# A change to a kernel

A Trainium2 kernel in Tile for eight cores. Each change is traced through the code before it is run; then its result is given, and at the end why.

## The inputs

From the reference program:

~~~python
D_MODEL = 1024
BATCH = 1
SEQ = 1024
DEPTH = 4
CTX_LEN = 256
GRID_W = 64
N_MIXERS = 3
WIDTH = D_MODEL
POOL_WINDOWS = (2, 4, 8, 16)
N_POOL_GROUPS = 4
POOL_GROUP = WIDTH // N_POOL_GROUPS
HEAD_DIM = 64
N_HEADS = WIDTH // HEAD_DIM
WIN_ROWS_MAX = 8
WIN_COLS = 16
CONV_WIDTH = 3
EPS = 1e-6
N_POOL_LAYERS = (DEPTH + 2) // 3
N_NA_LAYERS = (DEPTH + 1) // 3
N_CONV_LAYERS = DEPTH // 3
kernel_name = "hybrid_pool_natten_shortconv_dit"
_drawn_inputs = setup_float32
def setup_float32(seed: int = 0) -> dict:
    key = jax.random.key(0)
    ks = jax.random.split(key, 20)
    nrm = jax.random.normal
    d, w = D_MODEL, WIDTH
    return {
        "x": nrm(ks[0], (BATCH, SEQ, d), jnp.float32),
        "c": nrm(ks[1], (BATCH, d), jnp.float32),
        "ctx": nrm(ks[2], (BATCH, CTX_LEN, d), jnp.float32),
        "c_ctx": nrm(ks[3], (d,), jnp.float32),
        "norm_g": 1.0 + 0.02 * nrm(ks[4], (DEPTH, d), jnp.float32),
        "ada_w": 0.5 * d ** -0.5 * nrm(ks[5], (DEPTH, d, 3 * d), jnp.float32),
        "ada_b": 0.01 * nrm(ks[6], (DEPTH, 3 * d), jnp.float32),
        "pool_w_in": d ** -0.5 * nrm(ks[7], (N_POOL_LAYERS, d, 2 * w), jnp.float32),
        "pool_w_grp": POOL_GROUP ** -0.5 * nrm(ks[8], (N_POOL_LAYERS, N_POOL_GROUPS, POOL_GROUP, POOL_GROUP), jnp.float32),
        "pool_scale": 1.0 + 0.1 * nrm(ks[9], (N_POOL_LAYERS, w), jnp.float32),
        "pool_w_out": w ** -0.5 * nrm(ks[10], (N_POOL_LAYERS, w, d), jnp.float32),
        "na_w_in": d ** -0.5 * nrm(ks[11], (N_NA_LAYERS, d, 4 * w), jnp.float32),
        "na_rpb": 0.1 * nrm(ks[12], (N_NA_LAYERS, N_HEADS, 2 * WIN_ROWS_MAX - 1, 2 * WIN_COLS - 1), jnp.float32),
        "na_w_out": w ** -0.5 * nrm(ks[13], (N_NA_LAYERS, w, d), jnp.float32),
        "conv_w_in": d ** -0.5 * nrm(ks[14], (N_CONV_LAYERS, d, 4 * w), jnp.float32),
        "conv_dw": CONV_WIDTH ** -0.5 * nrm(ks[15], (N_CONV_LAYERS, CONV_WIDTH, w), jnp.float32),
        "conv_db": 0.01 * nrm(ks[16], (N_CONV_LAYERS, w), jnp.float32),
        "conv_w_out": w ** -0.5 * nrm(ks[17], (N_CONV_LAYERS, w, d), jnp.float32),
        "final_g": 1.0 + 0.02 * nrm(ks[18], (d,), jnp.float32),
    }
def setup_float32(seed=0):
    import zlib
    import numpy as np
    out = dict(_drawn_inputs(seed))
    spreads = {}
    factors = {'ctx': 2.981,
     'norm_g': 4.291,
     'ada_b': 3.778,
     'na_rpb': 8.0,
     'conv_db': 64.0,
     'final_g': 8.147}
    for name, (base, spread) in spreads.items():
        noise = np.random.default_rng([zlib.crc32(name.encode()), seed]).standard_normal(out[name].shape)
        drawn = base * np.exp(spread * noise) if base else spread * noise
        out[name] = __import__('jax').numpy.asarray(drawn.astype(out[name].dtype))
    for name, factor in factors.items():
        out[name] = (out[name] * factor).astype(out[name].dtype)
    return out
def setup_inputs():
    return {k: jnp.asarray(v).astype(jnp.bfloat16) for k, v in setup_float32(0).items()}
~~~

## The kernel

This version passes the check below. Parts that the changes do not touch are left out, as marked.

~~~python
import numpy as np
import ml_dtypes
import concourse.bass as bass
from concourse import mybir
from concourse.kernels.custom_comms.operand import get_peer_info
from concourse.libnrt import PhysicalAddress
BF = mybir.dt.bfloat16
H = mybir.dt.float16
F32 = mybir.dt.float32
ALU = mybir.AluOpType
ACTF = mybir.ActivationFunctionType
AX = mybir.AxisListType
GROUP = [list(range(8))]
EPS = 1e-6
WINDOWS = (2, 4, 8, 16)
NEG = -30000.0
def input_shard_spec():
    eight = ("core_a", "core_b", "hbm")
    return {
        "ada_w": (None, None, eight),
        "ada_b": (None, eight),
        "na_rpb": (None, eight, None, None),
    }
def _pool_tables(length, n):
# ... lines 25 to 27 left out
    for r in range(8):
        t0 = r * n
        for g, w in enumerate(WINDOWS):
            for o in range(n):
                t = t0 + o
                lo, hi = max(t - w // 2, 0), min(t + w // 2, length)
                for s in range(lo, hi):
                    v = 1.0 / (hi - lo)
# ... lines 36 to 43 left out
def _mask_tables():
    col = np.full((128, 4, 32), NEG, np.float32)
    row = np.full((128, 12), NEG, np.float32)
    starts = (0, 8, 24, 32)
    for p in range(128):
        ri, c = (p % 64) // 16, p % 16
        for cb in range(4):
            q = cb * 16 + c
            lo = min(max(q - 8, 0), 48) - starts[cb]
            col[p, cb, lo:lo + 16] = 0.0
        row[p, ri:ri + 8] = 0.0
    return col, row
def _side_start(r):
    return 32 * r - 8 * ((r + 7) // 8) - 8 * (r // 7)
def _perm():
    m = np.zeros((128, 128), np.float32)
    for p in range(128):
        h, ri, c = p // 64, (p % 64) // 16, p % 16
        m[h * 64 + (3 - ri) * 16 + (15 - c), p] = 1.0
    return m
def _bf(a):
    return np.ascontiguousarray(a).astype(ml_dtypes.bfloat16)
def _h(a):
    return np.ascontiguousarray(a).astype(np.float16)
def _logical_cores(node):
    found = [PhysicalAddress.from_phys(i, node_id=node) for i in range(128)]
    return {pa.to_logical(): pa for pa in found}
def kernel(tc, ins, outs):
# ... lines 72 to 103 left out
    with (
        tc.tile_pool(name="const", bufs=1) as cp,
        tc.tile_pool(name="wts", bufs=1) as wp,
        tc.tile_pool(name="acts", bufs=1) as ap_,
        tc.tile_pool(name="small", bufs=2) as sp,
        tc.tile_pool(name="dscr", bufs=1, space=bass.MemoryType.DRAM) as dp,
        tc.psum_pool(name="ps", bufs=2) as pp,
        tc.manual_schedule(engines={mybir.EngineType.PE, mybir.EngineType.Activation, mybir.EngineType.SP, mybir.EngineType.DVE, mybir.EngineType.Pool}),
    ):
        xin, cin = ins["x"][0], ins["ctx"][0]
        recent = []
        def wdma(dst, src, after=None):
            d = nc.sync.dma_start(out=dst, in_=src)
            sync = mybir.DependencyInfo(mybir.DependencyClass.Sync, mybir.DependencyReason.DATA)
            if len(recent) >= 5:
                tc.add_manual_dep(d.ins, recent[-5], sync, reason="bounded queue")
            if after is not None:
                tc.add_manual_dep(d.ins, after, sync, reason="behind the exchange")
            recent.append(d.ins.name)
        def load_ada(l, between=None, after=None):
            t = wp.tile([128, 8, 384], BF, name="ada", bufs=2)
            v = ins["ada_w"][l].rearrange("(k p) n -> p k n", p=128)
            for k in range(0, 8, 4):
                wdma(t[:, k:k + 4, :], v[:, k:k + 4, :], after)
                after = None
                if between is not None and k == 0:
                    between()
            return t
        ones = cp.tile([128, 128], H, name="ones")
        dve.memset(ones[:], 1.0)
        wz = ap_.tile([128, 512], BF, name="wz", tag="gs")
        dve.memset(wz[:], 0.0)
        hc0 = ap_.tile([128, 1024], BF, name="hc0", tag="hc")
        dve.memset(hc0[:], 0.0)
        ident = cp.tile([128, 128], H, name="ident")
        c_in = sp.tile([16, 128], BF, name="c_in", tag="p", bufs=6)
        ctan = sp.tile([128, 16], F32, name="ctan")
# ... lines 141 to 144 left out
        prm_a = sp.tile([44, 128], BF, name="prm_a", tag="p", bufs=6)
# ... lines 146 to 148 left out
        tabt = cp.tile([128, 864], H, name="tabt")
        nc.gpsimd.dma_start(out=tabt[:], in_=tab_d[bass.ds(p_pid * 128, 128), :])
        at_ = {}
        def own_index():
            p = nc.sync.partition_id()
            at_.update(own=p, next=(p + 1) % 8, prev=(p + 7) % 8, side=p * 32 - ((p + 7) // 8 + p // 7) * 8)
        ada0 = load_ada(0, own_index)
        sp_pid, s_next, s_prev = at_["own"], at_["next"], at_["prev"]
        xb = ap_.tile([128, 1024], BF, name="xb")
# ... lines 158 to 161 left out
        mhalf = cp.tile([128, 1], F32, name="mhalf")
        pool.memset(mhalf[:], -0.5)
        def load_half(src, src0, after=None, free=0):
            t = wp.tile([128, 8, 1024], BF, name="w16", bufs=4)
            v = src.rearrange("(k p) n -> p k n", p=128)
            for s in range(0, 1024, 512):
                for k in range(0, 8, 2):
                    wdma(t[:, k:k + 2, s:s + 512], v[:, k:k + 2, src0 + s:src0 + s + 512], after if free == 0 else None)
                    free -= 1
            return t
        def load_wout(src, after=None):
            t = wp.tile([128, 8, 1024], BF, name="wout", bufs=2)
            v = src.rearrange("(k p) n -> p k n", p=128)
            for k in range(8):
                wdma(t[:, k:k + 1, :], v[:, k:k + 1, :], after)
                after = None
            return t
        def load_grp(j):
            t = wp.tile([128, 4, 2, 256], BF, name="wgrp", bufs=1)
            for g in range(0, 4, 2):
                wdma(t[:, g:g + 2].rearrange("p g k n -> p (g k) n"), ins["pool_w_grp"][j, g:g + 2].rearrange("g (k p) n -> p (g k) n", p=128))
            return t
        w0u = load_half(ins["pool_w_in"][0], 0)
        w0g = load_half(ins["pool_w_in"][0], 1024)
        prm_b = sp.tile([48, 128], BF, name="prm_b", tag="p", bufs=6)
        cb_ = ap_.tile([32, 1024], BF, name="cb_")
        rdram = dp.tile([2, 512], BF, name="rdram")
        mflat = ap_.tile([128, 392], BF, name="mflat", tag="recvk")
        restt = ap_.tile([128, 268], H, name="restt", tag="tG")
# ... lines 191 to 206 left out
        def warm(n, src):
            ps = pp.tile([128, 512], F32, name="warm", tag="s2")
            for _ in range(n):
                pe.matmul(ps[:, 0:src.shape[1]], ones[:], src[:], start=True, stop=True)
        def condition():
            warm(6, wz)
            c_ps = pp.tile([128, 512], F32, name="mm")
            pe.matmul(c_ps[:, 0:16], c_in[:], ident[0:16, 0:16], start=True, stop=True)
            cpr = sp.tile([128, 16], F32, name="cpr")
            dve.tensor_copy(cpr[:], c_ps[:, 0:16])
            act.activation(ctan[:], cpr[:], ACTF.Tanh, scale=0.5)
            csl = sp.tile([128, 16], F32, name="csl")
            dve.scalar_tensor_tensor(csl[:], ctan[:], 1.0, cpr[:], op0=ALU.add, op1=ALU.mult)
            dve.tensor_scalar(cst[:].rearrange("p k w -> p w k"), csl[:].rearrange("p (w k) -> p w k", w=2), 0.5, None, op0=ALU.mult)
            warm(2, wz)
        cst = cp.tile([128, 8, 2], H, name="cst")
        prm = cp.tile([128, 92], F32, name="prm")
        hprm = cp.tile([128, 48], F32, name="hprm")
        def params(src, p0, p1):
            ps = pp.tile([128, 512], F32, name="pt")
            pe.matmul(ps[:, 0:p1 - p0], src[:], ident[0:p1 - p0, 0:p1 - p0], start=True, stop=True)
            dve.tensor_copy(prm[:, p0:p1], ps[:, 0:p1 - p0])
        def mod_part(l, wt, send, i, before_add=None):
            ps = pp.tile([128, 512], F32, name="pt")
            for t in range(3):
                for k in range(8):
                    pe.matmul(ps[:, 2 * t:2 * t + 2], wt[:, k, t * 128:(t + 1) * 128], cst[:, k, :], start=k == 0, stop=k == 7)
            if before_add is not None:
                before_add()
            dve.tensor_tensor(
                send[:, i * 6:(i + 1) * 6].rearrange("p (t w) -> p t w", w=2),
                ps[:, 0:6].rearrange("p (t w) -> p t w", w=2),
                prm[:, 32 + 3 * l:35 + 3 * l].unsqueeze(2).broadcast_to([128, 3, 2]),
                op=ALU.add,
            )
        def mod_share(layers, send):
            m = len(layers) * 6
            allm = sp.tile([128, 8, 18], F32, name="mall", tag=f"mall{layers[0]}", bufs=1)
            with tc.collective(replica_groups=GROUP, shared_outs=[allm[:, :, 0:m]], sems=1) as cc:
                inc = cc.remote_dma_broadcast_einops(allm[:, :, 0:m], send[:, 0:m], remote_sem=cc.sems[0], repeat="R p f -> S p R f")
                cc.wait_inc(cc.sems[0], inc, acquire=[allm[:, :, 0:m]])
            def take():
                out_ = {}
                for i, l in enumerate(layers):
                    md = cp.tile([128, 24, 2], F32, name=f"md{l}")
                    dve.tensor_copy(md[:].rearrange("p (R t) w -> p R (t w)", t=3), allm[:, :, i * 6:(i + 1) * 6])
                    out_[l] = {}
                    for w in range(2 if l < 2 else 1):
                        a = cp.tile([128, 8], F32, name=f"a{l}{w}")
                        dve.scalar_tensor_tensor(a[:], md[:, 8:16, w], 1.0, prm[:, 8 * l:8 * l + 8], op0=ALU.add, op1=ALU.mult)
                        out_[l][w] = (a, md[:, 0:8, w], md[:, 16:24, w])
                return out_
            return take
        def gate_eye(gcol):
            dg = sp.tile([128, 8, 128], H, name="dg", bufs=1)
            pool.tensor_tensor(dg[:], ident[:].unsqueeze(1).broadcast_to([128, 8, 128]), gcol.unsqueeze(2).broadcast_to([128, 8, 128]), op=ALU.mult)
            return dg
        def gate_row(l, w, gcol, dg=None):
            rows = 128 if w == 0 else 32
            dg = dg or gate_eye(gcol)
            gt = ap_.tile([rows, 1024], H, name=f"gate{l}{w}", tag=f"gate{l if w == 0 else 2}", bufs=1)
            gp = pp.tile([128, 1024], F32, name="s2")
            for hh in range(2):
                pe.matmul(gp[0:rows, hh * 512:(hh + 1) * 512], ones[:, 0:rows], dg[:, hh * 4:(hh + 1) * 4, :].rearrange("p a b -> p (a b)"), start=True, stop=True)
            act.copy(gt[:], gp[0:rows, :])
            return gt
        SEGS = ((0, 512), (512, 768), (768, 1024))
        def rms(src, rows, name, segs=((0, 1024),), aside=None):
            junk = sp.tile([128, 1024], BF, name="junk", bufs=1)
            ss = sp.tile([rows, 3], F32, name="ss" + name)
            r = sp.tile([rows, 1], F32, name="rs" + name)
            for i, (c0, c1) in enumerate(segs):
                act.activation(junk[0:rows, c0:c1], src[:, c0:c1], ACTF.Square, accum_out=ss[:, i:i + 1])
                if aside is not None:
                    aside(c0, c1)
            if len(segs) == 1:
                dve.tensor_scalar(ss[:, 0:1], ss[:, 0:1], 1024 * EPS, None, op0=ALU.add)
            else:
                dve.scalar_tensor_tensor(ss[:, 1:2], ss[:, 0:1], 1024 * EPS, ss[:, 1:2], op0=ALU.add, op1=ALU.add)
                dve.tensor_tensor(ss[:, 0:1], ss[:, 1:2], ss[:, 2:3], op=ALU.add)
            pool.tensor_tensor(r[:], ss[:, 0:1], mhalf[0:rows, :], op=ALU.pow)
            return r
        def exchange_edges(x, eb):
            sends = [(x[0:8, :], eb[0:8]), (x[120:128, :], eb[32:40])]
            with tc.collective(replica_groups=GROUP, shared_outs=[v for _, v in sends], sems=len(sends)) as cc:
                for (src, v), sm in zip(sends, cc.sems):
                    inc = cc.remote_dma_broadcast_einops(v, src, remote_sem=sm, repeat="R p f -> S p R f")
                    cc.wait_inc(sm, inc, acquire=[v])
        def take_edges(hc, eb):
            for off, slot in ((0, v_next), (32, v_prev)):
                dve.tensor_copy(hc[off:off + 8, :], eb[off:off + 8, bass.ds(slot, 1), :].rearrange("p a f -> p (a f)"))
        def ends(v, n):
            return bass.AP(v.tensor, v.offset, [list(v.ap[0]), [n, 4], [n - 8, 2], [1, 8]])
        def pool_layer(j, x, c, hc, mods, wu, wgt, wg, wo, eb=None, after_u=None, within_g=None, fold=None, fold_late=None):
            nt = 160 if c is not None else 128
            tx = ap_.tile([128, 640], H, name="tx", tag="tx")
            hw = 224 if c is not None else 64
            th_ = ap_.tile([128, hw], H, name="thx", tag="sendq" if c is not None else "thx")
            if c is not None:
                first_mods()
                take0 = mod_share([0], send0)
            rx = rms(x, 128, "x", ((0, 1024),) if c is not None else SEGS)
            if c is None:
# ... lines 310 to 312 left out
            if c is not None:
                rh = rms(hc, 128, "h")
                mods.update(take0()[0])
                (ac, bc, _) = mods[1]
                dve.tensor_scalar(th_[:], tabt[:, 640:640 + hw], rh[:], None, op0=ALU.mult)
                small_loads()
            (ax, bx, _) = mods[0]
            hD = ap_.tile([128, 8, 4, nt], H, name="hD", tag="big1")
            hI = ap_.tile([128, 8, nt], H, name="hI", tag="tA")
            mixed_in = ap_.tile([128, 8, nt], H, name="uD", tag="tB")
            gs = ap_.tile([128, 8, nt], H, name="gs")
            at = ap_.tile([128, 8, nt], H if j == 0 else BF, name="at")
            if c is None:
                xr = ap_.tile([128, 1024], H, name="xr", tag="xb")
# ... lines 327 to 330 left out
            def stage_i():
                for k in range(8):
                    ks = slice(k * 128, (k + 1) * 128)
                    t = pp.tile([128, 512], F32, name="ti", tag="pt" if k % 2 else "mm")
                    pe.matmul(t[:, 0:128], x[:, ks], tx[:, 512:640], start=True, stop=True, skip_group_check=True)
                    if k % 2 or c is not None:
                        dve.tensor_scalar(hI[:, k, 0:128], t[:, 0:128], ax[:, k:k + 1], bx[:, k:k + 1], op0=ALU.mult, op1=ALU.add)
                    else:
                        act.activation(hI[:, k, 0:128], t[:, 0:128], ACTF.Identity, bias=bx[:, k:k + 1], scale=ax[:, k:k + 1])
            def stage_d():
                for k in range(8):
                    ks = slice(k * 128, (k + 1) * 128)
                    t = pp.tile([128, 512], F32, name="td", tag="s2" if k % 2 else "pt" if c is None else "mm")
                    xd = t[:, 0:512].rearrange("p (g t) -> p g t", g=4)
                    pe.matmul(t[:, 0:512], x[:, ks], tx[:, 0:512], start=True, stop=False, skip_group_check=True)
                    if c is not None:
                        ti = pp.tile([128, 512], F32, name="ti", tag="pt")
# ... lines 348 to 356 left out
            def side_d(k):
                ks = slice(k * 128, (k + 1) * 128)
                tq = pp.tile([128, 512], F32, name="pt")
                pe.matmul(tq[:, 0:160], hc[:, ks], th_[:, 64:224], start=True, stop=True, skip_group_check=True)
                cd = tq[:, 0:128].rearrange("p (g t) -> p g t", g=4)
                dve.tensor_scalar(hD[:, k, :, 128:160], cd, ac[:, k:k + 1], None, op0=ALU.mult)
                dve.tensor_scalar(hI[:, k, 128:160], tq[:, 128:160], ac[:, k:k + 1], bc[:, k:k + 1], op0=ALU.mult, op1=ALU.add)
            def stage_u():
                for g in range(4):
                    ps = pp.tile([128, 512], F32, name="mm")
                    for e in range(2):
                        n = 2 * g + e
                        for k in range(8):
                            pe.matmul(ps[:, e * 128:(e + 1) * 128], wu[:, k, n * 128:(n + 1) * 128], hD[:, k, g, 0:128], start=k == 0, stop=k == 7)
                        if c is not None:
                            side_d(n)
                    act.copy(mixed_in[:, 2 * g:2 * g + 2, 0:128], ps[:, 0:256].rearrange("p (a t) -> p a t", a=2))
            def side_u():
                ps = pp.tile([128, 512], F32, name="mm")
                for n in range(8):
                    for k in range(8):
                        pe.matmul(ps[:, n * 32:(n + 1) * 32], wu[:, k, n * 128:(n + 1) * 128], hD[:, k, n // 2, 128:160], start=k == 0, stop=k == 7)
                act.copy(mixed_in[:, :, 128:160], ps[:, 0:256].rearrange("p (a t) -> p a t", a=8))
            def stage_g(within, groups=range(4), between=None):
                for g in groups:
                    within(g)
                    ps = pp.tile([128, 512], F32, name="mm")
# ... lines 384 to 389 left out
                    th = sp.tile([128, 2 * nt], F32, name="th")
                    act.activation(th[:], ps[:, 0:2 * nt], ACTF.Tanh, scale=0.5)
                    dve.scalar_tensor_tensor(gs[:, 2 * g:2 * g + 2, :].rearrange("p a t -> p (a t)"), th[:], 1.0, ps[:, 0:2 * nt], op0=ALU.add, op1=ALU.mult)
            def mix(g):
                ps2 = pp.tile([128, 512], F32, name="ym", tag="mm" if g % 2 else "pt")
                for e in range(2):
                    for cc_ in range(2):
                        pe.matmul(ps2[:, e * nt:(e + 1) * nt], wg[:, g, cc_, e * 128:(e + 1) * 128], mixed_in[:, 2 * g + cc_, :], start=cc_ == 0, stop=cc_ == 1)
                for e in range(2):
                    n = 2 * g + e
                    dve.scalar_tensor_tensor(at[:, n, :], ps2[:, e * nt:(e + 1) * nt], hprm[:, 8 * j + n:8 * j + n + 1], gs[:, n, :], op0=ALU.mult, op1=ALU.mult)
            def mix_out(wo, keep=None):
                y = [pp.tile([128, 512], F32, name="y", tag=tag) for tag in ("s2", "s2", "pt")]
                def part(ns, q):
                    (a, b) = SEGS[q]
                    for n in ns:
                        pe.matmul(y[q][:, 0:b - a], at[:, n, 0:128], wo[:, n, a:b], start=n == 0 and keep is None, stop=n == 7)
# ... lines 407 to 411 left out
                for q in range(3):
                    part(range(2), q)
                mix(3)
                for q in range(3):
                    part(range(2, 8), q)
                return y
            if c is None:
# ... lines 419 to 430 left out
        def out_proj(at, wo, late=False):
            parts = [pp.tile([128, 512], F32, name="y", tag=tag) for tag in ("s2", "mm", "pt")]
            every_n = range(8)
            order = [(0, range(6)), (1, range(6)), (2, range(2)), (0, (6, 7)), (1, (6, 7)), (2, range(2, 8))] if late else [(q, every_n) for q in range(3)]
            for q, ns in order:
                (a, b) = SEGS[q]
                for n in ns:
                    pe.matmul(parts[q][:, 0:b - a], at[:, n, 0:128], wo[:, n, a:b], start=n == 0, stop=n == 7)
            return parts
        def side_out(at, wo):
            y = pp.tile([128, 1024], F32, name="s2")
            for n in range(8):
                for k in range(8):
                    pe.matmul(y[:, n * 32:(n + 1) * 32], wo[:, k, n * 128:(n + 1) * 128], at[:, k, 128:160], start=k == 0, stop=k == 7)
            return y[:, 0:256].rearrange("p (k t) -> p k t", k=8)
        def residual(y, gate, src, rows, folded=()):
            xn_ = ap_.tile([rows, 1024], H, name=f"res{rows}", tag="resx" if rows == 128 else "tV", bufs=2 if rows == 128 else 1)
            for (a, b), ps in zip(SEGS, y):
                if (a, b) in folded:
                    dve.tensor_tensor(xn_[:, a:b], ps[0:rows, 0:b - a], src[:, a:b], op=ALU.add)
                    continue
                tmp = sp.tile([128, 512], H, name="rtmp")
                dve.tensor_tensor(tmp[0:rows, 0:b - a], ps[0:rows, 0:b - a], gate[:, a:b], op=ALU.mult)
                dve.tensor_tensor(xn_[:, a:b], tmp[0:rows, 0:b - a], src[:, a:b], op=ALU.add)
            return xn_
        def fold_gate(eng, wo, gate, ks, a, b):
            for k in ks:
                eng.tensor_tensor(wo[:, k, a:b], wo[:, k, a:b], gate[:, a:b], op=ALU.mult)
        mods0 = {}
        send0 = sp.tile([128, 18], F32, name="msend", bufs=2)
        def first_mods():
            condition()
            mod_part(0, ada0, send0, 0, lambda: params(prm_a, 0, 44))
            warm(5, wz)
            warm(1, xb[:, 0:512])
        sendm = sp.tile([128, 18], F32, name="msend", bufs=2)
        rmaskt = cp.tile([128, 12], H, name="rmaskt")
        joff = (8, 0, 0, -8)
        Tall = ap_.tile([128, 4, 28, 32], BF, name="Tall")
# ... lines 470 to 472 left out
        def after_u():
            params(prm_b, 44, 92)
            dve.tensor_scalar(hprm[:], prm[:, 44:92], 0.5, None, op0=ALU.mult)
            ps = pp.tile([128, 512], F32, name="pt")
            for k in range(8):
                pe.matmul(ps[:, k * 32:(k + 1) * 32], cb_[:, k * 128:(k + 1) * 128], ident[0:32, 0:32], start=True, stop=True)
            side["cT"] = ap_.tile([128, 8, 32], H, name="cT", tag="gate2")
            act.copy(side["cT"][:].rearrange("p k t -> p (k t)"), ps[:, 0:256])
        def bias_table():
            mps = pp.tile([128, 512], F32, name="pt")
            pe.matmul(mps[:, 0:392], restt[:, 0:128], mflat[:], start=True, stop=True)
            mtab = ap_.tile([128, 392], F32, name="mtab", tag="recvv")
# ... lines 485 to 487 left out
            for cb in range(4):
                def mview(i0, n):
                    o = 8 + joff[cb] + i0 * 31
                    m = mtab[:]
                    return bass.AP(m.tensor, m.offset + o, [list(m.ap[0]), [31, n], [1, 32]])
                cm = cmaskt[:, cb, :].unsqueeze(1).broadcast_to([128, 12, 32])
                pool.tensor_tensor(T1[:, cb], mview(0, 12), cm, op=ALU.add)
# ... lines 495 to 497 left out
        def within_g(g):
            if g == 1:
                gates0[0] = gate_row(0, 0, mods0[0][2])
            if g == 2:
                mod_part(1, ada1, sendm, 0)
                later.append(mod_share([1], sendm))
                bias_table()
        at, y = pool_layer(0, xb, cb_, hc0, mods0, w0u, w0g, g0, wo0, None, after_u, within_g)
        wq = load_half(ins["na_w_in"][0], 0)
        wk = load_half(ins["na_w_in"][0], 1024)
        wv = load_half(ins["na_w_in"][0], 2048)
        wg = load_half(ins["na_w_in"][0], 3072)
        x1 = residual(y, gates0[0], xb, 128)
        mods = {}
        def scaled_eye(r, rows, name):
            t = ap_.tile([rows, rows], H, name="se" + name, tag="tx" if rows == 128 else "thx")
            dve.tensor_scalar(t[:], tabt[0:rows, 512:512 + rows], r[:], None, op0=ALU.mult)
            return t
        hT = ap_.tile([128, 8, 160], H, name="hT")
        ex = scaled_eye(rms(x1, 128, "x", SEGS), 128, "x")
        yc = side_out(at, wo0)
        warm(6, x1[:, 0:512])
        mods.update(later[0]())
        def hidden(w, src, e, c0, n):
            (a, b, _) = mods[1][w]
            for k in range(8):
                ks = slice(k * 128, (k + 1) * 128)
                ps = pp.tile([128, 512], F32, name="pt" if k % 2 else "mm")
                pe.matmul(ps[:, 0:n], src[:, ks], e[:], start=True, stop=True)
                if k % 2:
                    dve.tensor_scalar(hT[:, k, c0:c0 + n], ps[:, 0:n], a[:, k:k + 1], b[:, k:k + 1], op0=ALU.mult, op1=ALU.add)
                else:
                    act.activation(hT[:, k, c0:c0 + n], ps[:, 0:n], ACTF.Identity, bias=b[:, k:k + 1], scale=a[:, k:k + 1])
        hidden(0, x1, ex, 0, 128)
        c1 = ap_.tile([128, 8, 32], H, name="c1", tag="tV")
        spread = lambda v: v.unsqueeze(2).broadcast_to([128, 8, 32])
        ctmp = sp.tile([128, 512], H, name="rtmp")
        ctv = ctmp[:, 0:256].rearrange("p (k t) -> p k t", k=8)
        dve.tensor_tensor(ctv, yc, spread(mods0[1][2]), op=ALU.mult)
        dve.tensor_tensor(c1[:], ctv, side["cT"][:], op=ALU.add)
        csq = sp.tile([128, 1024], BF, name="junk", bufs=1)
        act.activation(csq[:, 0:256], c1[:].rearrange("p k t -> p (k t)"), ACTF.Square)
        def proj(wt, nt, scale, send, hooks={}, late={}):
            for n in range(0, 8, 2):
                hooks.get(n, lambda: None)()
                ps = pp.tile([128, 512], F32, name="mm")
                for e in range(2):
                    for k in range(8):
                        pe.matmul(ps[:, e * nt:(e + 1) * nt], wt[:, k, (n + e) * 128:(n + e + 1) * 128], hT[:, k, 0:nt], start=k == 0, stop=k == 7)
                dst = send[:, n:n + 2, :].rearrange("p a t -> p (a t)")
                if (n // 2) % 2:
                    act.mul(dst, ps[:, 0:2 * nt], scale)
                else:
                    dve.tensor_scalar(dst, ps[:, 0:2 * nt], scale, None, op0=ALU.mult)
                late.get(n, lambda: None)()
        def to_heads(send, recv, cc, sem):
            inc = cc.remote_dma_broadcast_einops(recv[:], send[:], remote_sem=sem, rearrange="R p S f -> S p R f")
            cc.wait_inc(sem, inc, acquire=[recv[:]])
        cr = sp.tile([32, 2], F32, name="cr", bufs=1)
        crd = sp.tile([32, 32], H, name="crd", bufs=1)
        crow = {}
        def ctx_scale():
            ps = pp.tile([128, 512], F32, name="pt")
            for k in range(8):
                pe.matmul(ps[0:32, 0:1], csq[:, k * 32:(k + 1) * 32], ones[:, 0:1], start=k == 0, stop=k == 7)
            dve.tensor_scalar(cr[:, 0:1], ps[0:32, 0:1], 1024 * EPS, None, op0=ALU.add)
            pool.tensor_tensor(cr[:, 1:2], cr[:, 0:1], mhalf[0:32, :], op=ALU.pow)
            dve.tensor_scalar(crd[:], tabt[0:32, 512:544], cr[:, 1:2], None, op0=ALU.mult)
        def ctx_spread():
            crow[0] = pp.tile([128, 512], F32, name="pt")
            pe.matmul(crow[0][:, 0:32], ones[0:32, :], crd[:], start=True, stop=True)
        def hidden_ctx():
            (a, b, _) = mods[1][1]
            hc1 = hT[:, :, 128:160]
            dve.tensor_tensor(hc1, c1[:], crow[0][:, 0:32].unsqueeze(1).broadcast_to([128, 8, 32]), op=ALU.mult)
            dve.tensor_tensor(hc1, hc1, spread(a[:]), op=ALU.mult)
            dve.tensor_tensor(hc1, hc1, spread(b), op=ALU.add)
        QB = ap_.tile([128, 16, 128], H, name="QB", tag="big1")
        pool.memset(QB[:], 0.0)
        vT = ap_.tile([128, 8, 160], H, name="recvv")
        kT = ap_.tile([128, 8, 160], H, name="recvk")
        qT = ap_.tile([128, 8, 128], H, name="recvq")
        sv_ = ap_.tile([128, 8, 160], H, name="sendv", tag="tA")
        sk_ = ap_.tile([128, 8, 160], H, name="sendk", tag="tB")
        sq_ = ap_.tile([128, 8, 128], H, name="sendq")
        gs = ap_.tile([128, 8, 160], H, name="gs")
        th_ins = {}
        def gate_proj(n):
            ps = pp.tile([128, 512], F32, name="mm")
            for e in range(2):
                for k in range(8):
                    pe.matmul(ps[:, e * 128:(e + 1) * 128], wg[:, k, (n + e) * 128:(n + e + 1) * 128], hT[:, k, 0:128], start=k == 0, stop=k == 7)
            th = sp.tile([128, 256], F32, name="th4", tag="th")
            th_ins[n] = act.activation(th[:], ps[:, 0:256], ACTF.Tanh, scale=0.5)
            return lambda: dve.scalar_tensor_tensor(gs[:, n:n + 2, 0:128], th[:].rearrange("p (a t) -> p a t", a=2), 1.0, ps[:, 0:256].rearrange("p (a t) -> p a t", a=2), op0=ALU.add, op1=ALU.mult)
        def tok4(t, r0, nrow, c0, w):
            v = t[:, r0 // 2:(r0 + nrow) // 2, 0:128].rearrange("p r (s c) -> p r s c", s=2)
            return v[:, :, :, c0:c0 + w]
        starts = (0, 8, 24, 32)
        qrows = qT[:].rearrange("p r (s c) -> p (r s) c", s=2)
        def spread_q(h, eng):
            for rb in range(4):
                src = qrows[h * 64:(h + 1) * 64, rb * 4:(rb + 1) * 4, :].rearrange("p r (b c) -> p b r c", b=4)
                dst = QB[h * 64:(h + 1) * 64, rb * 4:(rb + 1) * 4, h * 64:(h + 1) * 64].rearrange("p b (r c) -> p b r c", r=4)
                eng.tensor_copy(dst, src)
        V = ap_.tile([128, 18, 128], H, name="V", tag="tV")
        vG = ap_.tile([128, 18, 128], H, name="vG", tag="tG")
        def regroup_v():
            for cb in range(4):
                (dve if cb < 3 else pool).tensor_copy(
                    vG[:, cb * 4:cb * 4 + 4, :].rearrange("p g (r c) -> p (g r) c", r=4).rearrange("p (a b) c -> p a b c", b=2),
                    tok4(vT, 0, 16, starts[cb], 32),
                )
            pool.tensor_copy(vG[:, 16:18, :].rearrange("p a (r c) -> p (a r) c", c=32), vT[:, :, 128:160])
        def values_ready(a0, a1):
            ps = pp.tile([128, 512], F32, name="mm")
            for a in range(a0, a1):
                pe.matmul(ps[:, (a - a0) * 128:(a - a0 + 1) * 128], vG[:, a, :], ident[:], start=True, stop=True)
            (act.copy if a0 % 8 == 0 else dve.tensor_copy)(V[:, a0:a1, :].rearrange("p a t -> p (a t)"), ps[:, 0:(a1 - a0) * 128])
        oT = ap_.tile([128, 16, 64], H, name="oT", tag="xb")
        tiles = []
        for rb in range(4):
            for cb in range(4):
                nr = 8 if rb in (0, 3) else 12
                tiles.append(dict(rb=rb, cb=cb, nr=nr, kr0=(0, 0, 4, 8)[rb], tab=(T0, T1, T1, T3)[rb], nl=nr // 4, lw=nr * 32, nch=nr // 4 + 2))
        def scores(d):
            rb, cb, lw = d["rb"], d["cb"], d["lw"]
            s = pp.tile([128, 1024], F32, name="s2")
            loc = s[:, 512 - lw:512]
            q = QB[:, rb * 4 + cb, :]
            pe.matmul(loc, ident[:], d["tab"][:, cb].rearrange("p r j -> p (r j)"), start=True, stop=False)
            pe.matmul(loc, q, tok4(kT, d["kr0"], d["nr"], starts[cb], 32), start=False, stop=True)
            pe.matmul(s[:, 512:768], q, kT[:, :, 128:160], start=True, stop=True)
            sv = s[:, 512 - lw:768]
            nm = sp.tile([128, 1], F32, name="nm", bufs=3)
            d["red"] = dve.tensor_reduce(nm[:], sv, axis=AX.X, op=ALU.max, negate=True)
            d["sv"], d["nm"] = sv, nm
        def weigh(d):
            lw, sv, nm = d["lw"], d["sv"], d["nm"]
            d["p"] = sp.tile([128, 640], H, name="p", bufs=6)
            d["sm"] = sp.tile([128, 1], F32, name="sm", bufs=6)
            return act.activation(d["p"][:, 0:lw + 256], sv, ACTF.Exp, bias=nm[:], accum_out=d["sm"][:])
        def normalise(d):
            rc_ = sp.tile([128, 1], F32, name="rc_", bufs=6)
            dve.reciprocal(rc_[:], d["sm"][:])
            p = d["p"][:, 0:d["lw"] + 256]
            pool.tensor_scalar(p, p, rc_[:], 0.5, op0=ALU.mult, op1=ALU.mult)
        def turn(d):
            pT = sp.tile([128, 5, 128], H, name="pT", bufs=3)
            pt = pp.tile([128, 1024], H, name="pt")
            n = d["nch"] * 128
            for c in range(d["nch"]):
                pe.transpose(pt[:, c * 128:(c + 1) * 128], d["p"][:, c * 128:(c + 1) * 128], ident[:])
            (act.copy if d["cb"] % 2 else dve.tensor_copy)(pT[:].rearrange("p a t -> p (a t)")[:, 0:n], pt[:, 0:n])
            d["pT"] = pT
        pair = {}
        def values(d):
            cb, nch, nl = d["cb"], d["nch"], d["nl"]
            if cb % 2 == 0:
                pair["o"] = pp.tile([128, 512], F32, name="mm")
            o = pair["o"][:, cb % 2 * 128:cb % 2 * 128 + 128]
            for c in range(nch):
                vt = V[:, cb * 4 + d["kr0"] // 4 + c, :] if c < nl else V[:, 16 + c - nl, :]
                pe.matmul(o, vt, d["pT"][:, c, :], start=c == 0, stop=c == nch - 1)
        def gather(d):
            rb, cb = d["rb"], d["cb"]
            if cb % 2 == 0:
                return
            for h in range(2):
                hs = slice(h * 64, (h + 1) * 64)
                src = pair["o"][hs, 0:256].rearrange("p (e q) -> p e q", e=2)[:, :, hs].rearrange("p e (r c) -> p r e c", r=4)
                dst = oT[hs, rb * 4:(rb + 1) * 4, (cb - 1) * 16:(cb + 1) * 16].rearrange("p r (e c) -> p r e c", e=2)
                dve.tensor_copy(dst, src)
        loads = {}
        def score(i):
            scores(tiles[i])
            weigh(tiles[i])
        with tc.collective(replica_groups=GROUP, shared_outs=[kT[:], qT[:]], sems=2) as cc:
            proj(wq, 128, 0.125, sq_, {2: ctx_scale, 4: lambda: (ctx_spread(), hidden_ctx())})
            dg1 = gate_eye(mods[1][0][2])
            to_heads(sq_, qT, cc, cc.sems[0])
            for cb in range(4):
                dve.tensor_tensor(T1[:, cb], T1[:, cb], rmaskt[:].unsqueeze(2).broadcast_to([128, 12, 32]), op=ALU.add)
            proj(wk, 160, 1.0, sk_)
            spread_q(1, pool)
            spread_q(0, dve)
            to_heads(sk_, kT, cc, cc.sems[1])
        with tc.collective(replica_groups=GROUP, shared_outs=[vT[:]], sems=1) as cc:
            gate1 = gate_row(1, 0, mods[1][0][2], dg1)
            proj(wv, 160, 1.0, sv_, late={4: lambda: scores(tiles[0])})
            to_heads(sv_, vT, cc, cc.sems[0])
            ex0 = weigh(tiles[0]).ins.name
        score(1)
        normalise(tiles[0])
        ada2, ada3 = load_ada(2, after=ex0), load_ada(3)
        wo1 = load_wout(ins["na_w_out"][0], ex0)
        part = gate_proj(0)
        score(2)
        part()
        normalise(tiles[1])
        regroup_v()
        part = gate_proj(2)
        score(3)
        part()
        normalise(tiles[2])
        LAG = 5
        for i in range(4, 17 + LAG):
            if LAG <= i < 16 + LAG:
                turn(tiles[i - LAG])
            if i < 16:
                score(i)
            if i == 4:
                values_ready(0, 4)
                values_ready(4, 8)
                values_ready(8, 12)
            if i == 5:
                values_ready(12, 16)
                values_ready(16, 18)
            if i > LAG:
                values(tiles[i - LAG - 1])
            if i <= 16:
                normalise(tiles[i - 1])
            if i > LAG:
                gather(tiles[i - LAG - 1])
            if i == 7:
                part()
            if i in (6, 16 + LAG):
                part = gate_proj(4 if i == 6 else 6)
            if i in (7, 8):
                mod_part(i - 5, (ada2, ada3)[i - 7], sendm, i - 7)
            if i == 9:
                take23 = mod_share([2, 3], sendm)
            if i == 17:
                fold_gate(pool, wo1, gate1, range(2), 512, 1024)
        part()
        mods.update(take23())
        cw = ins["conv_w_in"][0]
        wcg = load_half(cw, 3072)
        wcb = load_half(cw, 0)
        wcc = load_half(cw, 1024, th_ins[6].ins.name, 2)
        oA = ap_.tile([128, 8, 128], H, name="oA", tag="cb_")
        with tc.collective(replica_groups=GROUP, shared_outs=[oA[:]], sems=1) as cc:
            inc = cc.remote_dma_broadcast_einops(oA[:], oT[:].rearrange("p (s r) c -> p s (r c)", s=8), remote_sem=cc.sems[0], rearrange="R p S f -> S p R f")
            cc.wait_inc(cc.sems[0], inc, acquire=[oA[:]])
        fold_gate(pool, wo1, gate1, range(2, 4), 512, 1024)
        fold_gate(dve, wo1, gate1, range(4, 8), 512, 1024)
        at = ap_.tile([128, 8, 160], H, name="at")
        for n in range(0, 8, 4):
            got = dve.tensor_tensor(at[:, n:n + 4, 0:128], oA[:, n:n + 4, :], gs[:, n:n + 4, 0:128], op=ALU.mult)
        wcv = load_half(cw, 2048, got.ins.name)
        wo2 = load_wout(ins["conv_w_out"][0])
        wo3 = load_wout(ins["pool_w_out"][1])
        y = out_proj(at, wo1)
        x2 = residual(y, gate1, x1, 128, SEGS[1:])
        warm(8, x2[:, 0:512])
        ex = scaled_eye(rms(x2, 128, "x", SEGS), 128, "x")
        hT = ap_.tile([128, 8, 130], H, name="hT2", tag="hT")
        (a, b, _) = mods[2][0]
        for k in range(8):
            ks = slice(k * 128, (k + 1) * 128)
            ps = pp.tile([128, 512], F32, name="pt" if k % 2 else "mm")
            pe.matmul(ps[:, 0:128], x2[:, ks], ex[:], start=True, stop=True)
            if k % 2:
                dve.tensor_scalar(hT[:, k, 1:129], ps[:, 0:128], a[:, k:k + 1], b[:, k:k + 1], op0=ALU.mult, op1=ALU.add)
            else:
                act.activation(hT[:, k, 1:129], ps[:, 0:128], ACTF.Identity, bias=b[:, k:k + 1], scale=a[:, k:k + 1])
        es = sp.tile([128, 2, 8], H, name="es", bufs=1)
        dve.tensor_copy(es[:, 0, :], hT[:, :, 1])
        dve.tensor_copy(es[:, 1, :], hT[:, :, 128])
        eb = ap_.tile([128, 10, 16], H, name="eb")
        pool.memset(eb[:, 0, :], 0.0)
        pool.memset(eb[:, 9, :], 0.0)
        with tc.collective(replica_groups=GROUP, shared_outs=[eb[:, 1:9, :]], sems=1) as cc:
            inc = cc.remote_dma_broadcast_einops(eb[:, 1:9, :], es[:].rearrange("p a k -> p (a k)"), remote_sem=cc.sems[0], repeat="R p f -> S p R f")
            cc.wait_inc(cc.sems[0], inc, acquire=[eb[:, 1:9, :]])
        bgs = ap_.tile([128, 8, 128], BF, name="bgs", tag="recvq")
        for n in range(0, 8, 2):
            ps = pp.tile([128, 512], F32, name="mm")
            for e in range(4):
                c0 = (n + e % 2) * 128
                wt = wcb if e >= 2 else wcg
                for k in range(8):
                    pe.matmul(ps[:, e * 128:(e + 1) * 128], wt[:, k, c0:c0 + 128], hT[:, k, 1:129], start=k == 0, stop=k == 7)
            th = sp.tile([128, 256], F32, name="th2", tag="th")
            act.activation(th[:], ps[:, 0:256], ACTF.Tanh, scale=0.5)
            g2 = sp.tile([128, 256], F32, name="g2", tag="rtmp")
            dve.scalar_tensor_tensor(g2[:], th[:], 1.0, ps[:, 0:256], op0=ALU.add, op1=ALU.mult)
            if n == 2:
                gate2 = gate_row(2, 0, mods[2][0][2])
            if n == 4:
                gate3 = gate_row(3, 0, mods[3][0][2])
            dve.tensor_tensor(bgs[:, n:n + 2, :].rearrange("p a t -> p (a t)"), g2[:], ps[:, 256:512], op=ALU.mult)
            if n == 6:
                fold_gate(dve, wo2, gate2, range(2), 512, 1024)
            if n == 2:
                dve.tensor_copy(hT[:, :, 0], eb[:, bass.ds(v_pid, 1), 8:16].rearrange("p a k -> p (a k)"))
                dve.tensor_copy(hT[:, :, 129], eb[:, bass.ds(v_pid + 2, 1), 0:8].rearrange("p a k -> p (a k)"))
        hc = ap_.tile([128, 1024], H, name="hc")
        pool.memset(hc[:], 0.0)
        at = ap_.tile([128, 8, 160], BF, name="at")
        cvs = {}
        def conv_taps(n):
            cv = cvs.pop(n)
            t1 = sp.tile([128, 128], F32, name="t1", tag="p", bufs=6)
            wcol = lambda t: hprm[:, 16 + t * 8 + n:16 + t * 8 + n + 1]
            act.activation(t1[:], cv[:, 1:129], ACTF.Identity, bias=hprm[:, 40 + n:41 + n], scale=wcol(1))
            dve.scalar_tensor_tensor(t1[:], cv[:, 0:128], wcol(0), t1[:], op0=ALU.mult, op1=ALU.add)
            dve.scalar_tensor_tensor(t1[:], cv[:, 2:130], wcol(2), t1[:], op0=ALU.mult, op1=ALU.add)
            (pool if n < 6 else dve).tensor_tensor(at[:, n, 0:128], t1[:], bgs[:, n, :], op=ALU.mult)
        for n in range(8):
            ps = pp.tile([128, 512], F32, name="pt" if n % 2 else "mm")
            for e in range(2):
                wt = wcv if e else wcc
                for k in range(8):
                    pe.matmul(ps[:, e * 130:(e + 1) * 130], wt[:, k, n * 128:(n + 1) * 128], hT[:, k, :], start=k == 0, stop=k == 7)
            cg = sp.tile([128, 130], F32, name="cg", tag="p", bufs=6)
            act.copy(cg[:], ps[:, 0:130])
            cv = sp.tile([128, 130], F32, name="cv", tag="p", bufs=6)
            dve.tensor_tensor(cv[:], cg[:], ps[:, 130:260], op=ALU.mult)
            cvs[n] = cv
            if n:
                conv_taps(n - 1)
            if n < 6:
                fold_gate(dve, wo2, gate2, (n + 2,), 512, 1024)
        conv_taps(7)
        fold_gate(pool, wo3, gate3, range(4), 512, 1024)
        y = out_proj(at, wo2, True)
        x3 = residual(y, gate2, x2, 128, SEGS[1:])
        warm(8, x3[:, 0:512])
        eb3 = wp.tile([128, 8, 1024], H, name="w16", bufs=4)
        w3g = load_half(ins["pool_w_in"][1], 1024)
        g3 = load_grp(1)
        w3u = load_half(ins["pool_w_in"][1], 0)
        fing = ap_.tile([128, 1024], BF, name="fing", tag="recvv")
        nc.sync.dma_start(out=fing[:], in_=ins["final_g"][:].partition_broadcast(128))
        at, y = pool_layer(1, x3, None, hc, mods[3], w3u, w3g, g3, wo3, eb3, fold=lambda: fold_gate(pool, wo3, gate3, range(8), 0, 512), fold_late=lambda: fold_gate(dve, wo3, gate3, range(4, 8), 512, 1024))
        xf = ap_.tile([128, 1024], F32, name="xf", tag="big1")
        junk = sp.tile([128, 1024], BF, name="junk", bufs=1)
        ss = sp.tile([128, 3], F32, name="ssx")
        r = sp.tile([128, 1], F32, name="rsx")
        for i, ((c0, c1), ps) in enumerate(zip(SEGS, y)):
            act.activation(junk[:, c0:c1], ps[:, 0:c1 - c0], ACTF.Square, scale=1 / 32, accum_out=ss[:, i:i + 1])
            if i == 2:
                dve.tensor_tensor(ss[:, 0:1], ss[:, 1:2], ss[:, 2:3], op=ALU.add)
            dve.tensor_tensor(xf[:, c0:c1], ps[:, 0:c1 - c0], fing[:, c0:c1], op=ALU.mult)
            if i == 1:
                dve.scalar_tensor_tensor(ss[:, 1:2], ss[:, 0:1], EPS, ss[:, 1:2], op0=ALU.add, op1=ALU.add)
        pool.tensor_tensor(r[:], ss[:, 0:1], mhalf[:], op=ALU.pow)
        fin = ap_.tile([128, 1024], BF, name="fin", tag="recvk")
        dve.tensor_scalar(fin[:, 0:640], xf[:, 0:640], r[:], None, op0=ALU.mult)
        act.mul(fin[:, 640:1024], xf[:, 640:1024], r[:])
        every = wp.tile([128, 8, 1024], BF, name="w16", bufs=4)
        rows = out.rearrange("(r p) f -> p r f", p=128)
        with tc.collective(replica_groups=GROUP, shared_outs=[every[:]], sems=7) as cc:
            for arm in tc.SwitchCoreId([mybir.EngineType.Pool, mybir.EngineType.SP, mybir.EngineType.Activation]):
                rank = arm.logical % 8
                cores = [on_node[arm.node_id_4][arm.logical - rank + r] for r in range(8)]
                if rank:
                    to = get_peer_info(arm.pa, cores[0])
                    cc.remote_dma(every[:, rank, :], fin[:], remote_sem=cc.sems[rank - 1], pid=to.peer_pid, routing_id=to.peer_routing_id, dma_engine_mask=to.peer_dma_mask)
                else:
                    cc.wait_entry_barrier(synchronizes=[every[:]])
                    nc.sync.dma_start(out=rows[:, 0, :], in_=fin[:])
                    for r in (1, 3, 4, 5, 2, 7, 6):
                        inc = get_peer_info(cores[r], cores[0]).peer_dma_mask.bit_count()
                        cc.wait_inc(cc.sems[r - 1], inc, acquire=[every[:, r, :]])
                        (nc.scalar if r % 2 and r > 1 else nc.sync).dma_start(out=rows[:, r, :], in_=every[:, r, :])
~~~

## The check

Each version is built for the chip and then run in the instruction-level simulator with its race detector on. The run must end, and the outputs must be finite and agree with the reference within bounds. A version can fail by a data race, a semaphore race, a deadlock, NaN or inf, wrong values, a read of memory that it has not written, or a refusal by the build. The simulator fills memory that was never written with NaN and refuses most reads of bytes that still belong to an earlier tile. Tile gives a tile its slot at its first write; tiles of one tag take their slots in the order in which the code first writes them, while other ready work may be reordered; a deadlock over slots is found when the kernel is built. The race detector takes semaphore waits and drains, with what follows from them, as order. Queue order serves between TensorE's matmuls and transposes, except in the row-tile case below; on another engine it does not order a compute instruction's write after an earlier compute instruction's read, whatever the distance. It also counts as data races, when nothing orders them, two engines on one PSUM bank and 32-partition quadrant, reads included; two matmuls from different row tiles of one tiling mode into one bank and quadrant; and two Pool instructions in which different Q7 cores both read or both write the same 16 partitions, the cores being counted from each operand's start partition. A wait on an engine's compute instruction covers its earlier compute instructions. Most reads of SBUF or PSUM bytes last written under another tensor's name are refused, padding included.

## Change 1, to the kernel above

~~~diff
--- before.py
+++ after.py
@@ -700,37 +700,38 @@
         score(3)
         part()
         normalise(tiles[2])
-        LAG = 5
-        for i in range(4, 17 + LAG):
-            if LAG <= i < 16 + LAG:
-                turn(tiles[i - LAG])
+        turned = valued = 0
+        for i in range(4, 21):
+            upto = min(16, i - 4 + (i > 9) + (i > 12))
+            fresh = list(range(turned, upto))
+            for t in fresh[:1]:
+                turn(tiles[t])
             if i < 16:
                 score(i)
+            for t in fresh[1:]:
+                turn(tiles[t])
             if i == 4:
+                values_ready(16, 18)
                 values_ready(0, 4)
+            if i == 5:
                 values_ready(4, 8)
                 values_ready(8, 12)
-            if i == 5:
+            if i == 6:
                 values_ready(12, 16)
-                values_ready(16, 18)
-            if i > LAG:
-                values(tiles[i - LAG - 1])
+            ready = list(range(valued, turned))
+            for t in ready:
+                values(tiles[t])
             if i <= 16:
                 normalise(tiles[i - 1])
-            if i > LAG:
-                gather(tiles[i - LAG - 1])
-            if i == 7:
-                part()
-            if i in (6, 16 + LAG):
-                part = gate_proj(4 if i == 6 else 6)
-            if i in (7, 8):
-                mod_part(i - 5, (ada2, ada3)[i - 7], sendm, i - 7)
-            if i == 9:
-                take23 = mod_share([2, 3], sendm)
+            for t in ready:
+                gather(tiles[t])
+            turned, valued = max(turned, upto), turned
             if i == 17:
                 fold_gate(pool, wo1, gate1, range(2), 512, 1024)
-        part()
-        mods.update(take23())
+        assert valued == 16
+        parts = [gate_proj(4), gate_proj(6)]
+        mod_part(2, ada2, sendm, 0)
+        mod_part(3, ada3, sendm, 1)
         cw = ins["conv_w_in"][0]
         wcg = load_half(cw, 3072)
         wcb = load_half(cw, 0)
@@ -739,15 +740,19 @@
         with tc.collective(replica_groups=GROUP, shared_outs=[oA[:]], sems=1) as cc:
             inc = cc.remote_dma_broadcast_einops(oA[:], oT[:].rearrange("p (s r) c -> p s (r c)", s=8), remote_sem=cc.sems[0], rearrange="R p S f -> S p R f")
             cc.wait_inc(cc.sems[0], inc, acquire=[oA[:]])
+        for part in parts:
+            part()
+        take23 = mod_share([2, 3], sendm)
         fold_gate(pool, wo1, gate1, range(2, 4), 512, 1024)
-        fold_gate(dve, wo1, gate1, range(4, 8), 512, 1024)
         at = ap_.tile([128, 8, 160], H, name="at")
         for n in range(0, 8, 4):
             got = dve.tensor_tensor(at[:, n:n + 4, 0:128], oA[:, n:n + 4, :], gs[:, n:n + 4, 0:128], op=ALU.mult)
+        fold_gate(dve, wo1, gate1, range(4, 8), 512, 1024)
         wcv = load_half(cw, 2048, got.ins.name)
         wo2 = load_wout(ins["conv_w_out"][0])
         wo3 = load_wout(ins["pool_w_out"][1])
         y = out_proj(at, wo1)
+        mods.update(take23())
         x2 = residual(y, gate1, x1, 128, SEGS[1:])
         warm(8, x2[:, 0:512])
         ex = scaled_eye(rms(x2, 128, "x", SEGS), 128, "x")
~~~

### Trace

1. Hunks in order.
 - Attention loop: `LAG` gives way to `turned`/`valued` counters. `turn` (tag "pT", PSUM "pt"), `values` (PSUM "mm" through `pair["o"]`) and `gather` (writes `oT`) get a new cadence, and `values_ready` is spread over i = 4, 5, 6.
 - `gate_proj(4)`, `gate_proj(6)` and both `mod_part` calls move behind the loop. They touch "mm", "th", "pt" and `sendm`.
 - `part()` and `mod_share([2, 3], sendm)` move behind the `oA` collective. The `fold_gate` on dve follows the `at` products, and `take23()` follows `out_proj`.

2. The counters by hand, with `upto = min(16, i - 4 + (i > 9) + (i > 12))`.
 - i=4: upto 0, nothing fresh.
 - i=5: upto 1, fresh [0], ready empty. The tuple assignment reads the old `turned`, so turned=1 and valued=0.
 - i=6: fresh [1], ready [0].
 - i=9: fresh [4], ready [3], leaving turned=5 and valued=4.
 - i=10: upto 7, fresh [5, 6], ready [4].
 - i=11: fresh [7], ready [5, 6].
 - i=12: fresh [8], ready [7].
 - i=13: upto 11, fresh [9, 10], ready [8].
 - i=14: fresh [11], ready [9, 10].
 - i=18: fresh [15], ready [14].
 - i=19: ready [15], valued=16.
 - i=20: nothing is left, so `assert valued == 16` holds.

3. Is any tile turned before it is normalised? `normalise(tiles[i - 1])` handles tile t in trip t+1. The closest turns are those of tiles 10 to 15, such as tile 10 in trip 13 (normalised in 11) and tile 15 in trip 18 (normalised in 16). Each precedes its turn in the code, so the data dependency has the right direction.

4. Do slots in "p" and "pT" free in time?
 - "p" has 6 buffers. `weigh(i)` needs the slot of tile i-6, whose last reader is `turn(i-6)`. For i=6 that is tile 0, turned in trip 5; for i=15 it is tile 9, turned in trip 13.
 - "pT" has 3. In trip 10 tile 6 takes the slot of tile 3, which `values` read in trip 9. In trip 11 tile 7 takes that of tile 4, valued in trip 10. In trip 13 tiles 9 and 10 take those of 6 and 7, valued in trips 11 and 12.
 No slot waits on a later instruction of its own queue.

5. Is V ready? `values_ready(16, 18)` and `(0, 4)` run in trip 4, `(4, 8)` and `(8, 12)` in trip 5, and `(12, 16)` in trip 6 just before the first `values(tiles[0])`. The highest local index is 15, for cb=3, so all 18 blocks are written before any use.

6. Now the trips with two ready tiles, starting with i=11 and ready [5, 6]. The tile list gives rb = t // 4 and cb = t % 4.
 - In trip 10, `values(4)` has cb=0, so `pair["o"] = pp.tile(...)` makes a tile, called O45 here, and writes columns 0:128.
 - In trip 11, `values(5)` has cb=1 and writes O45 columns 128:256.
 - Still in trip 11, before any gather, `values(6)` has cb=2. Since `cb % 2 == 0`, `pair["o"]` is rebound to a new tile, O67, of which only columns 0:128 are written.
 - Then `for t in ready: gather(tiles[t])` runs. `gather(tiles[5])` has cb=1 and does not return early; it reads `pair["o"][hs, 0:256]`, which is now O67.
 Its view `[:, :, hs]` takes columns hs of both halves, e=0 and e=1. The e=1 half is columns 128:256 of O67.

7. Who has written O67 columns 128:256 by then? The only writer is `values(tiles[7])`, in trip 12, later in the code than `gather(tiles[5])`. Tile orders that write behind the gather's read, so no schedule can supply the data first. "mm" has two slots: O45 holds one, and O67 gets the slot of the pair for tiles 2 and 3, gathered in trip 9. Those upper columns were last written as that earlier tile. The check refuses most reads of bytes last written under another tile's name.

8. Could a matmul's bank-wide effect count as writing those columns? The Trainium skill's PSUM page says a group's first matmul clears the has_written bits over its bank and quadrants, not the data, and overwrites only its own output elements. Columns 128:256 keep the older tile's bytes, so the suspicion stands.

9. The fault recurs at i=14: ready [9, 10], where `values(10)` has cb=2 and rebinds the pair before `gather(tiles[9])`. Even if the read were allowed, `oT` for tiles 4, 5, 8 and 9 would hold wrong numbers, since neither O45 nor the pair tile of tiles 8 and 9 is ever gathered.

10. Would a build-time deadlock come sooner? O45 without a reader still has accessors `values(4)` and `values(5)`, so its release depends on those matmuls alone. O89 in trip 13 can take its slot. Behind the loop `gate_proj(4)` and `gate_proj(6)` hold both "mm" slots and both "th" slots until the two `part()` calls. Between them `mod_part` uses "pt", and `out_proj`, the next user of "mm", comes after the parts. No cycle appears.

11. The remaining moves. `th_ins[6]` exists before `load_half(cw, 1024, th_ins[6].ins.name, 2)`. `wg` is read by both gate projections before `wcv` replaces it, behind `got`. `gs[:, 4:8]` is written by the parts ahead of the `at` products. `sendm` columns 0:12 are filled before `mod_share([2, 3], sendm)`, and `take23()` precedes `mods[2][0]`. Each of these is in order. The left-out lines do not bear on the finding.

12. Weighing. The rebinding of `pair["o"]` between `values(5)` and `gather(5)` is fixed in the Python trace and certain on every schedule. The DVE copy in `gather(tiles[5])` reads 64 columns per head half of O67 that nothing has written under that name. Wrong values would follow only if that read were let through. The forecast is a refused read of stale PSUM in trip 11.

Verdict before the run: it reads memory that it has not written, or goes out of bounds (chance of passing: 3 in 100).

### Result

The version read memory that it had not written, or went out of bounds.

~~~text
concourse.bass_interp.WorkerFailure: Worker process crashed during simulation: 1 (exit code 1), 2 (exit code 1), 3 (exit code 1), 4 (exit code 1), 5 (exit code 1), 6 (exit code 1), 7 (exit code 1), 8 (exit code 1)
Worker 1 raised RuntimeError: Attempt to read data for psum tensor mm_1490 (id: 108) accessed memory that's potentially conflicting with
- mm_1400 (line 657, id: 99)
(The other workers' errors are in this exception's `raised`, and on stderr.)
~~~

## Trying a fix

Steps 6 and 7 found this fault: `mm_1490` fits O67, and `mm_1400`, whose line 657 is the `pp.tile` line in `values`, fits the earlier tile for 2 and 3. Each tile must keep its own pair's PSUM tile until `gather`; that also cures step 9.

~~~diff
--- before.py
+++ after.py
@@ -656,4 +656,5 @@
             if cb % 2 == 0:
                 pair["o"] = pp.tile([128, 512], F32, name="mm")
+            d["o"] = pair["o"]
             o = pair["o"][:, cb % 2 * 128:cb % 2 * 128 + 128]
             for c in range(nch):
@@ -666,5 +667,5 @@
             for h in range(2):
                 hs = slice(h * 64, (h + 1) * 64)
-                src = pair["o"][hs, 0:256].rearrange("p (e q) -> p e q", e=2)[:, :, hs].rearrange("p e (r c) -> p r e c", r=4)
+                src = d["o"][hs, 0:256].rearrange("p (e q) -> p e q", e=2)[:, :, hs].rearrange("p e (r c) -> p r e c", r=4)
                 dst = oT[hs, rb * 4:(rb + 1) * 4, (cb - 1) * 16:(cb + 1) * 16].rearrange("p r (e c) -> p r e c", e=2)
                 dve.tensor_copy(dst, src)
~~~

`gather(5)` and `gather(9)` now read tiles whose halves are both written. The new risk is the longer life of O45 beside O67. Two "mm" slots suffice: tiles 2 and 3 are gathered in trip 9, and O67 is gathered in trip 12, before trips 13 and 14 take new pairs. The "pT" and "p" counts hold through trip 18. A fault in the moved exchange, hidden until now, is the remaining doubt, and a small one. Chance of passing: 88 in 100.

The patched version passed the check.

The pass confirms that reading the kept pair cures the fault in trips 11 and 14 with no explicit dependency or wait added to the code; it was not run on a chip. No part of the change is given up, and no other place shows the slip. The moved exchange passed along with it, not alone.

## Why change 1 failed

The deciding rule, refusal of most reads of bytes last written under another tile's name, comes from the check and the message. Before the change, each trip ran at most one `values` and then its `gather`, so `pair["o"]` still named the odd tile's pair.

A chip would be harmed (not run): by the code, the pairs 4/5 and 8/9 are never copied out, and their columns of `oT` receive other tiles' PSUM contents.

The trace in hindsight. The forecast was right, by the true cause. Steps 6 and 7 decided it, and both hold. Recounting the trips and the "p", "pT" and "mm" slots gives the same numbers.

The patched version keeps the tail unchanged: `gate_proj` and `mod_part` behind the loop, the moved `mod_share` and `take23()`. Its pass settles, for the simulator, step 11's question of order. Step 10's question of a slot deadlock is settled for the failing version by its own run, which was built and reached the simulator; the patched version holds O45 until `gather(tiles[5])`, and it was built too. The recurrence in step 9 lies in the same lines, and the patched version does not have it.

To carry over. When a loop that handled one item per trip begins to handle several, check every name shared between its phases, such as `pair["o"]`: see whether a later item rebinds the name before an earlier item's last use of it. Here that is the trip in which an odd item and the next even one meet.
